# A change to a kernel

A Trainium2 kernel in Tile. Each change is traced through the code before it is run; then its result is given, and at the end why.

## The inputs

From the reference program:

~~~python
D_MODEL = 1024
BATCH = 1
SEQ = 512
DEPTH = 1
NSA_WIDTH = D_MODEL // 2
POOL_WIDTH = D_MODEL // 4
SGU_WIDTH = D_MODEL // 4
MIX_WIDTH = NSA_WIDTH + POOL_WIDTH + SGU_WIDTH
NSA_HEADS = 8
NSA_KV_GROUPS = 2
HEADS_PER_GROUP = NSA_HEADS // NSA_KV_GROUPS
HEAD_DIM = NSA_WIDTH // NSA_HEADS
KV_WIDTH = NSA_KV_GROUPS * HEAD_DIM
GATE_WIDTH = NSA_HEADS * 3
CMP_STRIDE = 16
CMP_LEN = 2 * CMP_STRIDE
CMP_HIDDEN = 2 * HEAD_DIM
SEL_BLOCK = 64
SEL_TOPK = 16
N_LOCAL_SEL = 2
SEL_RATIO = SEL_BLOCK // CMP_STRIDE
SEL_AGG = (1.0, 2.0, 2.0, 2.0, 1.0)
FORCE_SCORE = 1e9
WINDOW = 512
Q_BLOCK = 128
REL_BUCKETS = 32
REL_MAX_DIST = 1024
POOL_WINDOWS = (2, 4, 8, 16)
POOL_GROUPS = len(POOL_WINDOWS)
POOL_CH = POOL_WIDTH // POOL_GROUPS
SGU_GROUPS = 4
SGU_CH = SGU_WIDTH // SGU_GROUPS
SGU_CHUNK = 128
IN_WIDTHS = (NSA_WIDTH, KV_WIDTH, KV_WIDTH, KV_WIDTH, KV_WIDTH, KV_WIDTH, KV_WIDTH,
             GATE_WIDTH, POOL_WIDTH, SGU_WIDTH, SGU_WIDTH)
MEM_LEN = 256
def setup_inputs(seed: int = 0) -> dict:
    key = jax.random.key(seed)
    ks = iter(jax.random.split(key, 40))
    def nrm(shape, scale):
        return jax.random.normal(next(ks), shape, F32) * scale
    def gain(shape):
        return 1.0 + 0.1 * jax.random.normal(next(ks), shape, F32)
    L, D, H2 = DEPTH, D_MODEL, 2 * FFN_HIDDEN
    return {
        'x': nrm((BATCH, SEQ, D), 1.0),
        'mem': nrm((BATCH, MEM_LEN, D), 1.0),
        'rel_bias': nrm((REL_BUCKETS, NSA_HEADS), 0.2),
        'mix_norm_pre': gain((L, D)),
        'mix_norm_post': gain((L, D)),
        'w_in': nrm((L, D, IN_WIDTH), D ** -0.5),
        'cmp_pos': nrm((L, 2, CMP_LEN, HEAD_DIM), 0.1),
        'cmp_w1': nrm((L, 2, CMP_LEN, HEAD_DIM, CMP_HIDDEN), (CMP_LEN * HEAD_DIM) ** -0.5),
        'cmp_b1': nrm((L, 2, CMP_HIDDEN), 0.01),
        'cmp_w2': nrm((L, 2, CMP_HIDDEN, HEAD_DIM), CMP_HIDDEN ** -0.5),
        'cmp_b2': nrm((L, 2, HEAD_DIM), 0.01),
        'pool_w': nrm((L, POOL_GROUPS, POOL_CH, POOL_CH), POOL_CH ** -0.5),
        'pool_scale': gain((L, POOL_WIDTH)),
        'sgu_norm_g': gain((L, SGU_WIDTH)),
        'sgu_norm_b': nrm((L, SGU_WIDTH), 0.01),
        'sgu_w': nrm((L, SGU_GROUPS, SGU_CHUNK, SGU_CHUNK), SGU_CHUNK ** -0.5),
        'sgu_b': gain((L, SGU_GROUPS, SGU_CHUNK)),
        'w_out': nrm((L, MIX_WIDTH, D), MIX_WIDTH ** -0.5),
        'mem_norm_pre': gain((L, D)),
        'mem_norm_kv': gain((L, D)),
        'mem_norm_post': gain((L, D)),
        'w_mq': nrm((L, D, D), D ** -0.5),
        'w_mk': nrm((L, D, D), D ** -0.5),
        'w_mv': nrm((L, D, D), D ** -0.5),
        'w_mo': nrm((L, D, D), D ** -0.5),
        'ffn_norm_pre': gain((L, D)),
        'ffn_norm_post': gain((L, D)),
        'w_up': nrm((L, D, H2), D ** -0.5),
        'conv_w': nrm((L, CONV_WIDTH, H2), CONV_WIDTH ** -0.5),
        'conv_b': nrm((L, H2), 0.01),
        'w_down': nrm((L, FFN_HIDDEN, D), FFN_HIDDEN ** -0.5),
    }
def setup_inputs(seed=0):
    import zlib
    import numpy as np
    out = dict(_drawn_inputs(seed))
    spreads = {}
    factors = {'cmp_b1': 23.272, 'cmp_b2': 8.0, 'sgu_norm_b': 8.0, 'conv_b': 8.0}
    for name, (base, spread) in spreads.items():
        noise = np.random.default_rng([zlib.crc32(name.encode()), seed]).standard_normal(out[name].shape)
        drawn = base * np.exp(spread * noise) if base else spread * noise
        out[name] = __import__('jax').numpy.asarray(drawn.astype(out[name].dtype))
    for name, factor in factors.items():
        out[name] = (out[name] * factor).astype(out[name].dtype)
    return out
~~~

## The kernel

This version passes the check below. Parts that the changes do not touch are left out, as marked.

~~~python
import math
from contextlib import ExitStack
import numpy as np
import concourse.bass as bass
import concourse.tile as tile
from concourse import mybir
from concourse._compat import with_exitstack
F32 = mybir.dt.float32
F32R = mybir.dt.float32r
BF16 = mybir.dt.bfloat16
AF = mybir.ActivationFunctionType
OP = mybir.AluOpType
AX = mybir.AxisListType
PSUM = bass.MemoryType.PSUM
S, D, P = 512, 1024, 128
KT = D // P
TT = S // P
NH, HD = 8, 64
NCMP = S // 16 - 1
ML = 256
H2, FH = 5632, 2816
FT = FH // P
NBUCK = 32
XR = 640
EPS = 1e-6
BIG = 1e30
# ... lines 27 to 41 left out
def trunk_kernel(ctx, tc, x, mem, rel_bias, mix_norm_pre, mix_norm_post, w_in, cmp_pos, cmp_w1,
# ... lines 43 to 47 left out
    w_in, w_out, w_up, w_down = w_in[0], w_out[0], w_up[0], w_down[0]
    w_mq, w_mk, w_mv, w_mo = w_mq[0], w_mk[0], w_mv[0], w_mo[0]
    def pool_of(stack, name, bufs=1, **k):
        return stack.enter_context(tc.tile_pool(name=name, bufs=bufs, reuse_waits="tile", **k))
    def f(ap):
        return ap.bitcast(F32)
    def split(hi, lo, src, eng=None):
        lo_eng, hi_eng = eng if isinstance(eng, tuple) else (eng or nc.vector, None)
        return (nc.scalar.copy(hi, src) if hi_eng is None else hi_eng.tensor_copy(hi, src),
                lo_eng.tensor_tensor(lo, src, f(hi), OP.subtract))
# ... lines 58 to 62 left out
    def slot8(name, dt=F32):
        return mf.tile([P, 4, S], dt, name=name, tag="m8")
    def slot2(k, name, dt=F32):
        return mf.tile([P, S], dt, name=name, tag=f"m2{k}")
    def slot16(k, shape, name, dt=F32R):
        return rp.tile(shape, dt, name=name, tag=f"a{k}")
    ident = cst.tile([P, P], F32, name="ident")
    neghalf = cst.tile([P, 4], F32, name="neghalf")
    nc.vector.memset(neghalf, -0.5)
    tabA = cst.tile([P, P], F32, name="tabA")
    tabB = cst.tile([P, 89], F32, name="tabB")
    def small(name):
        return cst.tile([P, 4], F32, name=name, tag=name, bufs=4)
    def gain(dst, src):
        nc.sync.dma_start(dst, bass.AP(tensor=src.tensor, offset=src.offset, ap=[[0, P], [1, D]]))
        return dst
    def power(t, n):
        r = small("nr")[:, :n]
        nc.gpsimd.tensor_tensor(r, t, neghalf[:, :n], OP.pow)
        return r
    def norm_T(src, g, dst, i, junk, hn, pstile, parts=2):
        t = None
        for half in range(parts):
# ... lines 86 to 107 left out
    def post_first(o, g, y, junk):
        ss = small("ss")[:, 0:1]
        nc.scalar.activation(junk, o, AF.Square, accum_out=ss)
        t = small("nt2")[:, 0:1]
        nc.vector.tensor_scalar(t, ss, 1.0 / D, EPS, OP.mult, OP.add)
        nc.vector.tensor_tensor(y, o, g[:, 0:512], OP.mult)
        return t
    def post_second(o, g, y0, y1, t0, xs, junk, done=None):
        ss = small("s2")[:, 0:1]
        nc.scalar.activation(junk, o, AF.Square, accum_out=ss)
        nc.vector.tensor_tensor(y1, o, g[:, 512:1024], OP.mult)
        t = small("n2")[:, 0:1]
        nc.vector.scalar_tensor_tensor(t, ss, 1.0 / D, t0, OP.mult, OP.add)
        r = power(t, 1)
        for k, y in ((0, y0), (1, y1)):
            c = slice(k * 512, k * 512 + 512)
            nc.vector.scalar_tensor_tensor(xs[:, c], y, r, xs[:, c], OP.mult, OP.add)
            if done is not None:
                done(c)
    def raw_load(raw, parts, nk, half):
        ncol = sum(src.shape[1] for src in parts)
        rv = raw[:, :nk // 2 * ncol].rearrange("p (k c) -> p k c", k=nk // 2)
        c0 = 0
        for src in parts:
            w = src.shape[1]
            sr = src.rearrange("(k p) c -> p k c", p=P)
            nc.sync.dma_start(rv[:, :, c0:c0 + w], sr[:, half * nk // 2:(half + 1) * nk // 2, :])
            c0 += w
    def wload(parts, nk, ncol, pool=None, engs=(None, None), raws=None):
        pool = pool or wpool
        hi = pool.tile([P, 2048], F32R, name="wh")
        lo = pool.tile([P, 2048], F32R, name="wl")
        n = nk // 2 * ncol
        for half in range(2):
            raw = raws[half] if raws else wpool.tile([P, 1024], F32, name="wr", bufs=3)
            if not raws:
                raw_load(raw, parts, nk, half)
            split(hi[:, half * n:half * n + n], lo[:, half * n:half * n + n], raw[:, :n], engs[half])
        return (hi[:, :2 * n].rearrange("p (k c) -> p k c", k=nk),
                lo[:, :2 * n].rearrange("p (k c) -> p k c", k=nk))
    def mm3(o, lh, ll, rh, rl, first, last):
        nc.tensor.matmul(o, lh, rh, start=first, stop=False)
        nc.tensor.matmul(o, lh, rl, start=False, stop=False)
        nc.tensor.matmul(o, ll, rh, start=False, stop=last)
    def after(*insts):
        st = ExitStack()
        for i_ in insts:
            if i_ is not None:
                st.enter_context(tc.issue_after(i_.ins))
        return st
    FREE = (None,) * KT
    def chan(o, w, c0, act, h=None, pace=FREE):
        wh, wl = w
        ah, al = act
        hs = slice(None) if h is None else h
        for k in range(KT):
            with after(pace[k]):
                mm3(o, wh[:, k, c0:c0 + P], wl[:, k, c0:c0 + P], ah[:, hs, k, :], al[:, hs, k, :],
                    k == 0, k == KT - 1)
    def hv(o):
        return o.rearrange("p (h c) -> p h c", h=2)
    def chan_halves(jobs, act):
        for h in range(2):
            for o, w, c0 in jobs:
                chan(hv(o)[:, h], w, c0, act, h)
    def tokmm(o, act, i, w, kk, first, last, pace=FREE):
        h, c = i // 2, slice(i % 2 * P, i % 2 * P + P)
        for k in range(4):
            kt = kk * 4 + k
            with after(pace[k]):
                mm3(o, act[0][:, h, kt, c], act[1][:, h, kt, c], w[0][:, k, :], w[1][:, k, :],
                    first and k == 0, last and k == 3)
    def tokrow(o, act, i, ws, order, pace=FREE):
        for n, kk in enumerate(order):
            tokmm(o, act, i, ws[kk], kk, n == 0, n == 1, pace[n * 4:])
    def act_pair(pool, tag):
        return (pool.tile([P, 2, KT, 256], F32R, name=tag + "h", tag=tag + "h"),
                pool.tile([P, 2, KT, 256], F32R, name=tag + "l", tag=tag + "l"))
    mixn = slot8("mixn")
    mixs = [slot2(k, f"mixs{k}") for k in range(4)]
    hT = (slot16(0, [P, 2, KT, 256], "hTh"), slot16(1, [P, 2, KT, 256], "hTl"))
    with ExitStack() as at:
        att = pool_of(at, "att")
        ps = pool_of(at, "ps1", space=PSUM)
        def mm_tile():
            return ps.tile([P, S], F32, name="mm", tag="mm", bufs=2)
        def qk_tile(shape=(P, S)):
            return ps.tile(list(shape), F32, name="qk", tag="qk", bufs=3)
        def tp_tile():
            return ps.tile([P, 4, P], F32, name="tp", tag="tp", bufs=2)
        QA = [att.tile([P, 4, S], F32R, name=f"q{g}", tag=f"q{g}") for g in range(2)]
        Q = [QA[h // 4][:, h % 4, :] for h in range(NH)]
        KHL = [att.tile([P, 2, 2, S], F32R, name=f"khl{g}", tag=f"khl{g}") for g in range(2)]
        KH, KL = [k[:, 0] for k in KHL], [k[:, 1] for k in KHL]
        V = att.tile([P, TT, 2, 2, P], F32R, name="vall")
        KC = att.tile([P, 608], F32R, name="kc")
        CB = att.tile([P, NH, 32], F32, name="cb")
        scr2 = tc.dram_tile([NH, 16, XR // 16], F32, name="fscr2")
        VC = [att.tile([P, 4, P], F32R, name=f"vc{g}") for g in range(2)]
        G = att.tile([P, TT, 24], F32, name="gates")
        gx = att.tile([P, TT, 24], F32, name="gx")
        pc = att.tile([P, 2, 17], F32, name="pc")
        scr = tc.dram_tile([NH, XR], F32, name="fscr")
        with ExitStack() as p0:
            xp = pool_of(p0, "xp")
            xt = [xp.tile([P, D], F32, name=f"xt{i}") for i in range(TT)]
            grow = xp.tile([1, D], F32, name="grow")
            ones = xp.tile([1, P], F32, name="ones")
            nc.vector.memset(ones, 1.0)
            nc.scalar.dma_start(grow, mix_norm_pre)
            raws = [[xp.tile([P, D], F32, name=f"raw{a}{b}") for b in range(2)] for a in range(2)]
# ... lines 219 to 228 left out
            idi = xp.tile([P, P], mybir.dt.int32, name="idi")
            nc.gpsimd.iota(idi, pattern=[[1, P]], base=0, channel_multiplier=-1)
            nc.vector.tensor_scalar(ident, idi, 0.0, None, op0=OP.is_equal)
            junk = xp.tile([P, D], BF16, name="junk")
            gpre = [qk_tile(), ps.tile([P, S], F32, name="av", tag="av", bufs=1)]
            for half in range(2):
                nc.tensor.matmul(gpre[half], ones, grow[:, half * 512:half * 512 + 512], start=True, stop=True)
            def norm0(i):
                norm_T(xt[i], gpre, hT, i, junk,
                       lambda k: xp.tile([P, 512], F32, name="hn", tag="hn", bufs=2), tp_tile, 1)
            norm0(0)
            norm0(1)
            pl = (nc.gpsimd, nc.gpsimd)
            w_c = wload(c_parts, KT, 256, engs=pl, raws=raws[0])
            for i in range(2, TT):
                norm0(i)
            w_k = wload(k_parts, KT, 256, engs=pl, raws=raws[1])
            smA = xp.tile([P, P], F32, name="smA")
            smB = xp.tile([89, P], F32, name="smB")
# ... lines 248 to 257 left out
            oh = xp.tile([64, XR], F32, name="oh")
            q.dma_start(oh, onehot)
            q.dma_start(pc, pconst)
            rb = xp.tile([64, 32], F32, name="rb")
# ... lines 262 to 264 left out
            rbn = xp.tile([64, 32], F32, name="rbn")
            nc.vector.tensor_scalar(rbn[0:32], rb[0:32], -1.0, None, OP.mult)
            nc.vector.tensor_copy(rbn[32:64], rb[32:64])
            for tab, sm, n in ((tabA, smA, P), (tabB, smB, 89)):
                pt = tp_tile().rearrange("p a b -> p (a b)")
                nc.tensor.transpose(pt[:, :n], sm[:n, :], ident[:n, :n])
                nc.vector.tensor_copy(tab[:, :n], pt[:, :n])
            fs = xp.tile([32, XR], F32, name="fs")
            for a, b in ((0, 512), (512, XR)):
                pf = tp_tile().rearrange("p a b -> p (a b)")[:32, :b - a]
                nc.tensor.matmul(pf, rbn, oh[:, a:b], start=True, stop=True)
                nc.vector.tensor_copy(fs[:, a:b], pf)
            nc.gpsimd.dma_start(scr, fs[:NH])
            fs2 = xp.tile([32, 16, XR // 16], F32, name="fs2")
            nc.vector.tensor_copy(fs2.rearrange("p b k -> p k b"), fs.rearrange("p (k b) -> p k b", b=16))
            nc.gpsimd.dma_start(scr2, fs2[:NH])
            s2 = scr2 if isinstance(scr2, bass.AP) else scr2[:]
            for h in range(NH):
                nc.gpsimd.dma_start(CB[:, h, :], bass.AP(tensor=s2.tensor, offset=s2.offset + h * XR,
                                                       ap=[[1, 8], [XR // 16, 16], [1, 32]]))
            nc.vector.memset(f(KC), 0.0)
        def q_load(g, pool=None):
            return wload([w_in[:, g * 256:(g + 1) * 256]], KT, 256, pool,
                         engs=(None, None if g else nc.gpsimd))
        def q_proj(g, w, pace=FREE * 2):
            for t in range(2):
                o = mm_tile()
                chan(hv(o), w, t * P, hT, None, pace[t * KT:])
                for s in range(2):
                    qh = Q[g * 4 + t * 2 + s]
                    src = o[s * 64:(s + 1) * 64, :]
                    nc.scalar.activation(qh[0:64, :], src, AF.Copy, scale=-0.125)
                    nc.vector.scalar_tensor_tensor(qh[64:128, :], src, -0.125, f(qh[0:64, :]),
                                                   OP.mult, OP.subtract)
        with ExitStack() as p1:
            cp = pool_of(p1, "cp")
            jobs = [(mm_tile(), w_c, 0), (mm_tile(), w_c, P), (qk_tile(), w_k, 0), (qk_tile(), w_k, P)]
            chan_halves(jobs, hT)
            w_q = q_load(0, cp)
            bk = []
            for kind in range(2):
                o = jobs[kind][0]
                b = cp.tile([P, 16, 2, NCMP], F32, name=f"bk{kind}")
                bk.append(b)
                for g in range(2):
                    for par in range(2):
                        src = o[g * 64:(g + 1) * 64, :]
                        src = bass.AP(tensor=src.tensor, offset=src.offset + par,
                                      ap=[src.ap[0], [2, 16], [16, NCMP]])
                        pos = tabA[par * 64:(par + 1) * 64, kind * 16:kind * 16 + 16]
                        nc.vector.tensor_tensor(
                            b[par * 64:(par + 1) * 64, :, g, :], src,
                            pos[:, :, None].to_broadcast([64, 16, NCMP]), OP.add)
            for br in range(2):
                o = jobs[2 + br][0]
                for g in range(2):
                    src = o[g * 64:(g + 1) * 64, :]
                    for r in range(2):
                        nc.scalar.copy(KH[g][r * 64:r * 64 + 64, br, :], src)
                    for r in range(2):
                        rr = slice(r * 64, r * 64 + 64)
                        nc.vector.tensor_tensor(KL[g][rr, br, :], src, f(KH[g][rr, br, :]), OP.subtract)
            hid = []
            for kind in range(2):
                w1 = []
                w1s = cmp_w1[0, kind].rearrange("(m two) d e -> (two d) m e", two=2)
                for m in range(2):
                    t_ = cp.tile([P, 1024], F32, name=f"w1_{kind}{m}")
                    nc.sync.dma_start(t_.rearrange("p (m e) -> p m e", m=8), w1s[:, m * 8:m * 8 + 8, :])
                    w1.append(t_)
                po = mm_tile()[:, :2 * NCMP]
                for m in range(16):
                    nc.tensor.matmul(po, w1[m // 8][:, m % 8 * P:m % 8 * P + P],
# ... lines 338 to 341 left out
                if kind == 0:
                    h = cp.tile([P, 2, 32], F32, name="hk")
# ... lines 344 to 346 left out
                else:
                    for g in range(2):
                        h = cp.tile([P, 4, 32], F32, name=f"hv{g}")
# ... lines 350 to 354 left out
            w2k = cp.tile([P, P], F32, name="w2k")
            for j in range(2):
                nc.sync.dma_start(w2k[:, j * 64:(j + 1) * 64], cmp_w2[0, 0])
            w2v = cp.tile([P, 64], F32, name="w2v")
            nc.sync.dma_start(w2v, cmp_w2[0, 1])
            b2v = cp.tile([P, 64], F32, name="b2v")
            b2a = cmp_b2[0, 1:2, :]
            nc.sync.dma_start(b2v, bass.AP(tensor=b2a.tensor, offset=b2a.offset, ap=[[0, P], [1, 64]]))
            bm = cp.tile([P, 4], F32, name="bm")
            nc.vector.memset(bm, 0.0)
            for h in range(4):
                nc.vector.memset(bm[32 * h:32 * h + 32, h:h + 1], 1.0)
            po = mm_tile()[:, :64]
            nc.tensor.matmul(po, w2k, hid[0].rearrange("p g c -> p (g c)"), start=True, stop=True)
            kc = cp.tile([P, 2, 32], F32, name="kc")
            nc.vector.tensor_scalar(kc, po.rearrange("p (g c) -> p g c", g=2), tabB[:, 88:89], None, OP.add)
            for g in range(2):
                split(KC[:, 96 + 256 * g:128 + 256 * g], KC[:, 224 + 256 * g:256 + 256 * g], kc[:, g])
            for g in range(2):
                po = mm_tile()[:, :64]
                nc.tensor.matmul(po, hid[1 + g].rearrange("p h c -> p (h c)"), w2v, start=True, stop=True)
                vt = cp.tile([P, 64], F32, name=f"vt{g}")
                nc.vector.tensor_tensor(vt, po, b2v, OP.add)
                vb = cp.tile([P, 4, 64], F32, name=f"vb{g}")
                nc.vector.tensor_tensor(vb, vt[:, None, :].to_broadcast([P, 4, 64]),
                                        bm[:, :, None].to_broadcast([P, 4, 64]), OP.mult)
                split(VC[g][:, :, 0:64], VC[g][:, :, 64:128], vb)
            q_proj(0, w_q)
            ws = [wload([w_in[kk * 512:kk * 512 + 512, 896:1024],
                         w_in[kk * 512:kk * 512 + 512, 1152:1304]], 4, 280, engs=(nc.gpsimd, nc.gpsimd))
                  for kk in range(2)]
            for i in range(TT):
                o = mm_tile()
                tokrow(o[:, :280], hT, i, ws, (0, 1))
                src = o[:, :256].rearrange("p (b g d) -> p b g d", b=2, g=2)
                nc.scalar.copy(V[:, i, :, :, 0:64], src)
                nc.vector.tensor_tensor(V[:, i, :, :, 64:128], src, f(V[:, i, :, :, 0:64]), OP.subtract)
                nc.vector.tensor_copy(gx[:, i, :], o[:, 256:280])
            nc.scalar.activation(G, gx, AF.Exp, scale=-1.0)
            nc.vector.tensor_scalar(G, G, 1.0, None, OP.add)
            nc.vector.reciprocal(G.rearrange("p a b -> p (a b)"), G.rearrange("p a b -> p (a b)"))
        with ExitStack() as p2:
            pp = pool_of(p2, "pp", 2)
            GV = G.rearrange("p i (h b) -> p i h b", b=3)
            sa_ = scr if isinstance(scr, bass.AP) else scr[:]
            MT, PC = {}, {}
            def load_bias(g):
                for p_ in range(2):
                    m = pp.tile([P, 2, S], F32, name="mbias", tag="mbias", bufs=2)
                    nc.sync.dma_start(m, bass.AP(tensor=sa_.tensor, offset=sa_.offset + (4 * g + 2 * p_) * XR,
                                                 ap=[[1, P], [XR, 2], [1, S]]))
                    MT[g, p_] = m
            def cmp_attention(g):
                ct = qk_tile()
                for h in range(4):
                    for hl in range(2):
                        c0 = 256 * g + 128 * hl + 96 - 32 * h
                        nc.tensor.matmul(ct, KC[:, c0:c0 + P], Q[g * 4 + h],
                                         start=h + hl == 0, stop=h + hl == 4)
                sc = pp.tile([P, TT, 4, 32], F32, name="sc", bufs=1)
                cs = sc.rearrange("p i h c -> p (i h c)")
                nc.scalar.copy(cs, ct)
                pcs = qk_tile((P, TT, P))
                for i in range(TT):
                    nc.tensor.transpose(pcs[:, i, :], cs[:, i * P:(i + 1) * P], ident)
                pcs = pcs.rearrange("p i (h c) -> p i h c", h=4)
                nc.gpsimd.memset(sc, BIG)
                for i in range(TT):
                    n = min(8 * i + 7, NCMP)
                    mb = CB[:, g * 4:g * 4 + 4, 8 * i + 7 - n:8 * i + 7][:, :, ::-1]
                    nc.vector.tensor_tensor(sc[:, i, :, :n], pcs[:, i, :, :n], mb, OP.add)
                nm = pp.tile([P, 16], F32, name="nm")
                scf = sc.rearrange("p i h c -> p (i h) c")
                nc.vector.tensor_reduce(nm, scf, AX.X, OP.min)
                nc.vector.tensor_scalar(nm, nm, 1e29, None, OP.min)
                nc.vector.tensor_tensor(scf, scf, nm[:, :, None].to_broadcast([P, 16, 32]), OP.subtract)
                nc.scalar.activation(sc, sc, AF.Exp, scale=-1.0)
                sm = pp.tile([P, TT, 4], F32, name="sms")
                smf = sm.rearrange("p i h -> p (i h)")
                nc.vector.tensor_reduce(smf, scf, AX.X, OP.add)
                nc.vector.tensor_scalar(smf, smf, 1.0, None, OP.max)
                nc.vector.reciprocal(smf, smf)
                nc.vector.tensor_tensor(sm, sm, GV[:, :, g * 4:g * 4 + 4, 0], OP.mult)
                nc.vector.tensor_tensor(scf, scf, smf[:, :, None].to_broadcast([P, 16, 32]), OP.mult)
                pt = tp_tile()
                for i in range(TT):
                    nc.tensor.transpose(pt[:, i, :], sc[:, i].rearrange("p h c -> p (h c)"), ident)
                PC[g] = (pp.tile([P, TT, P], F32R, name="pch", tag="pch", bufs=1),
                         pp.tile([P, TT, P], F32R, name="pcl", tag="pcl", bufs=1))
                split(PC[g][0], PC[g][1], pt)
            steps, AV = [], {}
            def scores(i, g, hp):
                n = P * (i + 1)
                nm = pp.tile([P, 2, 2], F32, name="anm", bufs=3)
                sm = pp.tile([P, 2, 2], F32, name="asm", bufs=3)
                pr = []
                for h_ in range(2):
                    hh = g * 4 + hp * 2 + h_
                    lq = Q[hh][:, i * P:(i + 1) * P]
                    pb = pp.tile([P, 2, S], F32, name="pb", bufs=6)
                    pr.append(pb)
                    ob = []
                    if i < 2:
                        o = qk_tile((P, 2, n))
                        nc.tensor.matmul(o, lq, KH[g][:, :, :n], start=True, stop=False)
                        nc.tensor.matmul(o, lq, KL[g][:, :, :n], start=False, stop=True)
                        ob = [o[:, 0, :], o[:, 1, :]]
                    else:
                        for br in range(2):
                            o = qk_tile((P, n))
                            nc.tensor.matmul(o, lq, KH[g][:, br, :n], start=True, stop=False)
                            nc.tensor.matmul(o, lq, KL[g][:, br, :n], start=False, stop=True)
                            ob.append(o)
                    for br in range(2):
                        mb = MT[g, hp][:, h_, 0:n][:, ::-1]
                        nc.vector.tensor_tensor_reduce(pb[:, br, :n], ob[br], mb, 1.0, BIG,
                                                       OP.add, OP.min, accum_out=nm[:, h_, br:br + 1])
                        nc.scalar.activation(pb[:, br, :n], pb[:, br, :n], AF.Exp,
                                             bias=nm[:, h_, br:br + 1], scale=-1.0,
                                             accum_out=sm[:, h_, br:br + 1])
                smf = sm.rearrange("p h b -> p (h b)")
                nc.vector.tensor_scalar(smf, smf, 1.0, None, OP.max)
                nc.vector.reciprocal(smf, smf)
                for h_ in range(2):
                    hh = g * 4 + hp * 2 + h_
                    for br in range(2):
                        nc.gpsimd.tensor_scalar(pr[h_][:, br, :n], pr[h_][:, br, :n], sm[:, h_, br:br + 1],
                                                GV[:, i, hh, 1 + br:2 + br], OP.mult, OP.mult)
                return pr
            def values(i, g, hp, pr):
                if hp == 0:
                    AV[g] = ps.tile([P, 4, P], F32, name="av", tag="av", bufs=1)
                av = AV[g]
                for j in range(i + 1):
                    pt = tp_tile()
                    for br in range(2):
                        for h_ in range(2):
                            tr = nc.tensor.transpose(pt[:, br * 2 + h_, :],
                                                     pr[h_][:, br, j * P:(j + 1) * P], ident)
                    steps.append(tr)
                    th = pp.tile([P, 4 * P], F32R, name="pth")
                    tl = pp.tile([P, 4 * P], F32R, name="ptl")
                    split(th, tl, pt.rearrange("p h q -> p (h q)"))
                    ao = av[:, 2 * hp:2 * hp + 2, :]
                    for br in range(2):
                        lv = V[:, j, br, g, :]
                        c = slice(br * 256, br * 256 + 256)
                        nc.tensor.matmul(ao, lv, th[:, c], start=(hp == 0 and j == 0 and br == 0), stop=False,
                                         skip_group_check=True)
                        nc.tensor.matmul(ao, lv, tl[:, c], start=False, stop=False, skip_group_check=True)
                if hp == 0:
                    return
                for h in range(4):
                    for w_ in PC[g]:
                        nc.tensor.matmul(av[:, h, :], VC[g][:, h, :], w_[:, i, :], start=False,
                                         stop=(h == 3 and w_ is PC[g][1]), skip_group_check=True)
                at_ = pp.tile([P, 4, P], F32, name="avt", tag="avt", bufs=1)
                nc.scalar.copy(at_, av)
                for s in range(2):
                    nc.vector.tensor_tensor(mixn[s * 64:s * 64 + 64, 2 * g:2 * g + 2, i * P:(i + 1) * P],
                                            at_[0:64, s::2, :], at_[64:128, s::2, :], OP.add)
            def attention(i, g):
                for hp in range(2):
                    values(i, g, hp, scores(i, g, hp))
            def spread(a, b, n):
                at = [a + (b - a) * k / n for k in range(n)]
                return [steps[min(int(20 * u), len(steps) - 1)] if u > 0 else None for u in at]
            def tp4():
                return mm_tile().rearrange("p (a b) -> p a b", a=4)
            def q_one():
                q_proj(1, q_load(1), spread(0, 0.6, 16))
                load_bias(1)
            sp = pool_of(p2, "sp")
            sgg = sp.tile([P, 256], F32, name="sgg")
            sgb = sp.tile([P, 256], F32, name="sgb")
            wsg, wsT = [mixs[k].rearrange("p (h s) -> p h s", h=4) for k in (2, 3)]
            uv = sp.tile([P, TT, 512], F32, name="uv")
            vn = uv[:, :, 256:512]
            def sgu_ws():
                for t_, s_ in ((sgg, sgu_norm_g), (sgb, sgu_norm_b)):
                    nc.sync.dma_start(t_, bass.AP(tensor=s_.tensor, offset=s_.offset, ap=[[0, P], [1, 256]]))
                nc.sync.dma_start(wsg, sgu_w[0].rearrange("h t s -> t h s"))
                nc.gpsimd.affine_select(wsg, wsg, pattern=[[0, 4], [-1, P]], compare_op=OP.is_ge, fill=0.0,
                                        base=0, channel_multiplier=1)
                pt = tp_tile()
                for h in range(4):
                    nc.tensor.transpose(pt[:, h, :], wsg[:, h, :], ident)
                nc.scalar.copy(wsT, pt)
            def sgu_in():
                ws = [wload([w_in[kk * 512:kk * 512 + 512, 1560:2072]], 4, 512, engs=(None, nc.gpsimd))
                      for kk in range(2)]
                for i in range(TT):
                    o = mm_tile()
                    tokrow(o, hT, i, ws, (0, 1))
                    nc.scalar.copy(uv[:, i, :], o)
            def pool_in():
                w = wload([w_in[:, 1304:1560]], KT, 256, engs=(nc.gpsimd, nc.gpsimd))
                pace = spread(0.6, 1.0, 16)
                for t in range(2):
                    o = mm_tile()
                    chan(hv(o), w, t * P, hT, None, pace[t * KT:])
                    nc.scalar.copy(mixs[t], o)
            def sgu_gate():
                nc.scalar.activation(uv, uv, AF.Gelu_apprx_tanh)
                mv = sp.tile([P, TT, 2], F32, name="mv")
                st = sp.tile([P, TT, 6], F32, name="st")
# ... lines 561 to 563 left out
                vr = sp.tile([P, TT], F32, name="vr")
                nc.vector.tensor_scalar(vr, mv[:, :, 1], EPS, None, OP.add)
                rs = power(vr, TT)
                for i in range(TT):
                    nc.vector.tensor_scalar(vn[:, i, :], vn[:, i, :], mv[:, i, 0:1], rs[:, i:i + 1],
                                            OP.subtract, OP.mult)
                nc.gpsimd.tensor_tensor(vn, vn, sgg[:, None, :].to_broadcast([P, TT, 256]), OP.mult)
                nc.gpsimd.tensor_tensor(vn, vn, sgb[:, None, :].to_broadcast([P, TT, 256]), OP.add)
            def sgu_mix():
                for h in range(4):
                    ov = mm_tile()[:, :256].rearrange("p (n c) -> p n c", n=TT)
                    c = slice(h * 64, (h + 1) * 64)
                    nc.tensor.matmul(ov, wsT[:, h, :], vn[:, :, c], start=True, stop=True)
                    nc.vector.scalar_tensor_tensor(uv[:, :, c], ov, tabA[:, 36 + h:37 + h], uv[:, :, c],
                                                   OP.add, OP.mult)
                for c in range(2):
                    pt = tp4()
                    for i in range(TT):
                        nc.tensor.transpose(pt[:, i, :], uv[:, i, c * P:(c + 1) * P], ident)
                    nc.scalar.copy(mixs[2 + c], pt.rearrange("p a b -> p (a b)"))
            def pool_mix():
                pw = sp.tile([P, 2, P], F32, name="pw")
                nc.gpsimd.memset(pw, 0.0)
                for gi in range(4):
                    r = (gi % 2) * 64
                    nc.sync.dma_start(pw[r:r + 64, gi // 2, r:r + 64], pool_w[0, gi])
                sa, sb = [sp.tile([P, 16 + S], F32, name=n_) for n_ in ("sa", "sb")]
                for z in (sa, sb):
                    nc.gpsimd.memset(z[:, 0:16], 0.0)
                ptmp = sp.tile([P, 16], F32, name="ptmp")
                def shift_add(dst, a_, d, r):
                    nc.gpsimd.tensor_tensor(dst[r, 16:], a_[r, 16:], a_[r, 16 - d:16 + S - d], OP.add)
                hip = slice(64, P)
                allp = slice(0, P)
                for t in range(2):
                    pf = mixs[t]
                    nc.gpsimd.tensor_tensor(sa[:, 17:], pf[:, 1:], pf[:, :S - 1], OP.add)
                    nc.gpsimd.tensor_copy(sa[:, 16:17], pf[:, 0:1])
                    if t == 1:
                        shift_add(sb, sa, 2, allp)
                        shift_add(sa, sb, 4, allp)
                    shift_add(sb, sa, 8 if t else 2, hip)
                    nc.vector.tensor_copy(sa[hip, 16:], sb[hip, 16:])
                    nc.vector.tensor_tensor(ptmp, sa[:, 16:32], pc[:, t, 1:17], OP.mult)
                    nc.vector.tensor_tensor(sb[:, 16:32], ptmp, pf[:, 0:16], OP.subtract)
                    nc.vector.scalar_tensor_tensor(sb[:, 32:], sa[:, 32:], pc[:, t, 0:1], pf[:, 16:],
                                                   OP.mult, OP.subtract)
                    o = mm_tile()
                    nc.tensor.matmul(o, pw[:, t, :], sb[:, 16:], start=True, stop=True)
                    nc.scalar.activation(mixs[t], o, AF.Identity, scale=tabA[:, 34 + t:35 + t])
            def mem_rows():
                mt = att.tile([P, 2, D], F32, name="mt", tag="q0")
                gk = att.tile([P, 2, D], F32, name="gk", tag="khl0")
                gain(gk[:, 0], mem_norm_kv)
                for i in range(2):
                    nc.sync.dma_start(mt[:, i], mem[i * P:(i + 1) * P, :])
                    norm_T(mt[:, i], gk[:, 0], mn, i, gk[:, 1, 0:512],
                           lambda k: mt[:, i, k * 512:k * 512 + 512], tp4)
            mn2 = slot16(0, [P, 2, 1, KT, ML], "mn")
            km2 = slot16(1, [P, 2, KT, ML], "km")
            mn = (mn2[:, 0], mn2[:, 1])
            km = (km2[:, 0], km2[:, 1])
            def mem_keys():
                for c in range(4):
                    w = wload([w_mk[:, c * 256:(c + 1) * 256]], KT, 256, engs=(nc.gpsimd, None))
                    o = mm_tile()
                    for t in range(2):
                        chan(o[:, t * 256:(t + 1) * 256], w, t * P, mn, 0)
                    ov = o.rearrange("p (t m) -> p t m", t=2)
                    split(km[0][:, 2 * c:2 * c + 2, :], km[1][:, 2 * c:2 * c + 2, :], ov)
            load_bias(0)
            cmp_attention(0)
            attention(0, 0)
            attention(1, 0)
            attention(2, 0)
            attention(3, 0)
            sgu_in()
            q_one()
            cmp_attention(1)
            sgu_ws()
            pool_in()
            attention(0, 1)
            mem_rows()
            attention(1, 1)
            sgu_gate()
            attention(2, 1)
            attention(3, 1)
            pool_mix()
            sgu_mix()
            mem_keys()
    xpool = pool_of(ctx, "xpool")
    bact = pool_of(ctx, "bact")
    xt = [xpool.tile([P, D], F32, name=f"xr{i}") for i in range(TT)]
    for i in range(TT):
        nc.sync.dma_start(xt[i], x[i * P:(i + 1) * P, :])
    junk = xpool.tile([P, 512], BF16, name="junk2")
    ps = pool_of(ctx, "ps3", space=PSUM)
    def tb_tile():
        return ps.tile([P, 4, P], F32, name="tb", tag="tb", bufs=2)
    def mmb():
        return ps.tile([P, S], F32, name="mb", tag="mb", bufs=6)
    with ExitStack() as pm:
        gp = pool_of(pm, "gp")
        aact = pool_of(pm, "aact")
        def gtile(src):
            return gain(gp.tile([P, D], F32, name="gain", tag="gain", bufs=2), src)
        def mix_block(act, wsrc, gpo, gn, nxt, engs=(None, None)):
            ys = slot8("y")
            t0 = [None] * TT
            o4 = [mmb() for _ in range(TT)]
            for n, kk in enumerate((1, 0)):
                w = wload([wsrc[kk * 512:kk * 512 + 512, 0:512]], 4, 512, engs=engs)
                for i in range(TT):
                    tokmm(o4[i], act, i, w, kk, n == 0, n == 1)
            for i in range(TT):
                t0[i] = post_first(o4[i], gpo, ys[:, i, :], junk)
            ends = []
            with ExitStack() as px:
                wx = pool_of(px, "wx")
                ws_ = {kk: wload([wsrc[kk * 512:kk * 512 + 512, 512:1024]], 4, 512, wx if kk else None)
                       for kk in (1, 0)}
                for i in range(TT):
                    o = mmb()
                    prev = ends[i - 2][0] if i >= 2 else None
                    tokrow(o, act, i, ws_, (1, 0), FREE[:5] + (prev,) + FREE[:2])
                    post_second(o, gpo, ys[:, i, :], slot2(i % 2, "pn"), t0[i], xt[i], junk)
                    ends.append(norm_T(xt[i], gn, nxt, i, junk, lambda k: slot2(2 + k, "hn2"), tb_tile))
# ... lines 691 to 699 left out
        with ExitStack() as p3:
            mp = pool_of(p3, "mp")
            vmh = mp.tile([P, 2, D], F32R, name="vmh")
            vml = mp.tile([P, 2, D], F32R, name="vml")
            for half in range(2):
                ws = [wload([w_mv[kk * 512:kk * 512 + 512, half * 512:half * 512 + 512]], 4, 512)
                      for kk in range(2)]
                for i in range(2):
                    o = mmb()
                    tokrow(o, mn, i, ws, (0, 1))
                    c = slice(half * 512, half * 512 + 512)
                    split(vmh[:, i, c], vml[:, i, c], o)
            qmh, qml = act_pair(bact, "bact")
            def q_evac(o, ct):
                nc.scalar.activation(qmh[:, :, ct, :], hv(o), AF.Copy, scale=-1.0 / 16)
                nc.vector.scalar_tensor_tensor(qml[:, :, ct, :], hv(o), -1.0 / 16, f(qmh[:, :, ct, :]),
                                               OP.mult, OP.subtract)
            jobs = []
            for c in range(2):
                w = wload([w_mq[:, c * 256:(c + 1) * 256]], KT, 256)
                jobs += [(mmb(), w, 0), (mmb(), w, P)]
            chan_halves(jobs, h2)
            for ct, (o, _, _) in enumerate(jobs):
                q_evac(o, ct)
            for c in range(2, 4):
                w = wload([w_mq[:, c * 256:(c + 1) * 256]], KT, 256)
                for t in range(2):
                    o = mmb()
# ... lines 728 to 730 left out
            pball = slot16(0, [P, 4, 2, 2, ML], "pball", F32)
            units = [(half, hp) for half in range(2) for hp in range(2)]
            for u, (half, hp) in enumerate(units):
                pb = pball[:, u]
                nm = mp.tile([P, 2, 2], F32, name="mnm", tag="mnm", bufs=2)
                sm = mp.tile([P, 2, 2], F32, name="msm", tag="msm", bufs=2)
                for ii in range(2):
                    c = slice(ii * P, ii * P + P)
                    o = ps.tile([P, 2, ML], F32, name="mb", tag="mb", bufs=6)
                    for h_ in range(2):
                        for dt in range(2):
                            k = 2 * (hp * 2 + h_) + dt
                            mm3(o[:, h_, :], qmh[:, half, k, c], qml[:, half, k, c], km[0][:, k, :], km[1][:, k, :],
                                dt == 0, dt == 1)
                    nc.vector.tensor_reduce(nm[:, ii, :], o, AX.X, OP.min)
                    for h_ in range(2):
                        nc.scalar.activation(pb[:, ii, h_, :], o[:, h_, :], AF.Exp,
                                             bias=nm[:, ii, h_:h_ + 1], scale=-1.0,
                                             accum_out=sm[:, ii, h_:h_ + 1])
                    nc.vector.reciprocal(sm[:, ii, :], sm[:, ii, :])
                    for h_ in range(2):
                        nc.vector.tensor_scalar(pb[:, ii, h_, :], pb[:, ii, h_, :],
                                                                 sm[:, ii, h_:h_ + 1], None, OP.mult)
            for u, (half, hp) in enumerate(units):
                pb = pball[:, u]
                if u % 2:
                    pt4 = [slot2(k, "mpt", F32R) for k in range(4)]
                else:
                    p8 = slot8("mpt8", F32R)
                    pt4 = [p8[:, k, :] for k in range(4)]
# ... lines 761 to 766 left out
                for h_ in range(2):
                    h = hp * 2 + h_
                    o = ps.tile([P, 2, 256], F32, name="mb", tag="mb", bufs=6)
                    hc = slice(h_ * 256, h_ * 256 + 256)
# ... lines 771 to 779 left out
        wu = pool_of(rstack, "wu", 2, side="right")
        ends = mix_block(oT, w_mo, gtile(mem_norm_post), gtile(ffn_norm_pre), h3, (nc.gpsimd, nc.gpsimd))
    def post(o, a, nn):
        c = slot2(nn % 4, "cv")
        nc.scalar.activation(c, o, AF.Identity, bias=tabA[:, 40 + a:41 + a], scale=tabB[:, 44 + a:45 + a])
        nc.vector.scalar_tensor_tensor(c[:, 1:], o[:, :S - 1], tabB[:, a:a + 1], c[:, 1:], OP.mult, OP.add)
        nc.vector.scalar_tensor_tensor(c[:, 2:], o[:, :S - 2], tabA[:, 84 + a:85 + a], c[:, 2:],
                                       OP.mult, OP.add)
        return c
    def glu(cg, cvl, j):
        nc.scalar.activation(cg, cg, AF.Gelu_apprx_tanh)
        nc.vector.tensor_tensor(cvl, cg, cvl, OP.mult)
        split(gTh[:, j, :], gTl[:, j, :], cvl)
    def up_load(jp, b, pool=None):
        return wload([w_up[:, b * FH + jp * 256:b * FH + jp * 256 + 256]], KT, 256, pool)
# ... lines 795 to 804 left out
    gTh = fp.tile([P, FT, S], F32R, name="gTh")
    gTl = fp.tile([P, FT, S], F32R, name="gTl")
    gfin = gain(fp.tile([P, D], F32, name="gfin"), ffn_norm_post)
# ... lines 808 to 844 left out
_INS = ['x', 'mem', 'rel_bias', 'mix_norm_pre', 'mix_norm_post', 'w_in', 'cmp_pos', 'cmp_w1', 'cmp_b1',
# ... lines 846 to 848 left out
def kernel(**inputs):
# ... lines 850 to 853 left out
    def add(name, a):
        a = np.ascontiguousarray(a)
        arrays[f"in_{name}_dram"] = a
        args.append(nc.dram_tensor(f"in_{name}_dram", a.shape, mybir.dt.from_np(a.dtype),
                                   kind="ExternalInput").ap())
# ... lines 859 to 863 left out
    args.append(nc.dram_tensor("out_0_dram", (1, S, D), F32, kind="ExternalOutput").ap())
# ... lines 865 to 869 left out
~~~

## The check

Each version is built for the chip and then run in the instruction-level simulator with its race detector on. The run must end, and the outputs must be finite and agree with the reference within bounds. A version can fail by a data race, a semaphore race, a deadlock, NaN or inf, wrong values, a read of memory that it has not written, or a refusal by the build. The simulator fills memory that was never written with NaN and refuses most reads of bytes that still belong to an earlier tile. Tile gives a tile its slot at its first write; tiles of one tag take their slots in the order in which the code first writes them, while other ready work may be reordered; a deadlock over slots is found when the kernel is built. The race detector takes semaphore waits and drains, with what follows from them, as order. Queue order serves between TensorE's matmuls and transposes, except in the row-tile case below; on another engine it does not order a compute instruction's write after an earlier compute instruction's read, whatever the distance. It also counts as data races, when nothing orders them, two engines on one PSUM bank and 32-partition quadrant, reads included; two matmuls from different row tiles of one tiling mode into one bank and quadrant; and two Pool instructions in which different Q7 cores both read or both write the same 16 partitions, the cores being counted from each operand's start partition. A wait on an engine's compute instruction covers its earlier compute instructions. Most reads of SBUF or PSUM bytes last written under another tensor's name are refused, padding included.

## Change 1, to the kernel above

~~~diff
--- before.py
+++ after.py
@@ -380,19 +380,6 @@
                                         bm[:, :, None].to_broadcast([P, 4, 64]), OP.mult)
                 split(VC[g][:, :, 0:64], VC[g][:, :, 64:128], vb)
             q_proj(0, w_q)
-            ws = [wload([w_in[kk * 512:kk * 512 + 512, 896:1024],
-                         w_in[kk * 512:kk * 512 + 512, 1152:1304]], 4, 280, engs=(nc.gpsimd, nc.gpsimd))
-                  for kk in range(2)]
-            for i in range(TT):
-                o = mm_tile()
-                tokrow(o[:, :280], hT, i, ws, (0, 1))
-                src = o[:, :256].rearrange("p (b g d) -> p b g d", b=2, g=2)
-                nc.scalar.copy(V[:, i, :, :, 0:64], src)
-                nc.vector.tensor_tensor(V[:, i, :, :, 64:128], src, f(V[:, i, :, :, 0:64]), OP.subtract)
-                nc.vector.tensor_copy(gx[:, i, :], o[:, 256:280])
-            nc.scalar.activation(G, gx, AF.Exp, scale=-1.0)
-            nc.vector.tensor_scalar(G, G, 1.0, None, OP.add)
-            nc.vector.reciprocal(G.rearrange("p a b -> p (a b)"), G.rearrange("p a b -> p (a b)"))
         with ExitStack() as p2:
             pp = pool_of(p2, "pp", 2)
             GV = G.rearrange("p i (h b) -> p i h b", b=3)
@@ -442,6 +429,20 @@
                 PC[g] = (pp.tile([P, TT, P], F32R, name="pch", tag="pch", bufs=1),
                          pp.tile([P, TT, P], F32R, name="pcl", tag="pcl", bufs=1))
                 split(PC[g][0], PC[g][1], pt)
+            def v_proj():
+                ws = [wload([w_in[kk * 512:kk * 512 + 512, 896:1024],
+                             w_in[kk * 512:kk * 512 + 512, 1152:1304]], 4, 280, engs=(nc.gpsimd, nc.gpsimd))
+                      for kk in range(2)]
+                for i in range(TT):
+                    o = mm_tile()
+                    tokrow(o[:, :280], hT, i, ws, (0, 1))
+                    src = o[:, :256].rearrange("p (b g d) -> p b g d", b=2, g=2)
+                    nc.scalar.copy(V[:, i, :, :, 0:64], src)
+                    nc.vector.tensor_tensor(V[:, i, :, :, 64:128], src, f(V[:, i, :, :, 0:64]), OP.subtract)
+                    nc.vector.tensor_copy(gx[:, i, :], o[:, 256:280])
+                nc.scalar.activation(G, gx, AF.Exp, scale=-1.0)
+                nc.vector.tensor_scalar(G, G, 1.0, None, OP.add)
+                nc.vector.reciprocal(G.rearrange("p a b -> p (a b)"), G.rearrange("p a b -> p (a b)"))
             steps, AV = [], {}
             def scores(i, g, hp):
                 n = P * (i + 1)
@@ -513,17 +514,17 @@
                 for s in range(2):
                     nc.vector.tensor_tensor(mixn[s * 64:s * 64 + 64, 2 * g:2 * g + 2, i * P:(i + 1) * P],
                                             at_[0:64, s::2, :], at_[64:128, s::2, :], OP.add)
-            def attention(i, g):
+            def attention(i, g, ahead=None):
                 for hp in range(2):
-                    values(i, g, hp, scores(i, g, hp))
+                    pr = ahead.get((i, g, hp)) if ahead else None
+                    values(i, g, hp, pr or scores(i, g, hp))
             def spread(a, b, n):
                 at = [a + (b - a) * k / n for k in range(n)]
                 return [steps[min(int(20 * u), len(steps) - 1)] if u > 0 else None for u in at]
             def tp4():
                 return mm_tile().rearrange("p (a b) -> p a b", a=4)
             def q_one():
-                q_proj(1, q_load(1), spread(0, 0.6, 16))
-                load_bias(1)
+                q_proj(1, q_load(1))
             sp = pool_of(p2, "sp")
             sgg = sp.tile([P, 256], F32, name="sgg")
             sgb = sp.tile([P, 256], F32, name="sgb")
@@ -632,13 +633,16 @@
                     ov = o.rearrange("p (t m) -> p t m", t=2)
                     split(km[0][:, 2 * c:2 * c + 2, :], km[1][:, 2 * c:2 * c + 2, :], ov)
             load_bias(0)
+            ahead = {k: scores(*k) for k in ((0, 0, 0), (0, 0, 1), (1, 0, 0))}
             cmp_attention(0)
-            attention(0, 0)
-            attention(1, 0)
+            v_proj()
+            attention(0, 0, ahead)
+            attention(1, 0, ahead)
             attention(2, 0)
             attention(3, 0)
+            q_one()
             sgu_in()
-            q_one()
+            load_bias(1)
             cmp_attention(1)
             sgu_ws()
             pool_in()
~~~

### Trace

1. The diff, in its order.
 - Hunk 1 removes from `p1` the load of w_in columns 896:1024 and 1152:1304, four `tokrow` products into `mm` banks, the writes of `V` and `gx`, and the three instructions that write `G`.
 - Hunk 2 puts the same lines into `v_proj()`, defined inside `p2`. Tags touched: `wh`, `wl`, `wr`, `mm`. Tiles: `V`, `gx`, `G`.
 - Hunk 3 gives `attention` an `ahead` dictionary; a found entry replaces the call to `scores`. `q_one` loses its `spread(0, 0.6, 16)` pacing and its `load_bias(1)`.
 - Hunk 4 calls `scores` for (0,0,0), (0,0,1), (1,0,0) right after `load_bias(0)`, then `cmp_attention(0)`, then `v_proj()`. `q_one()` moves before `sgu_in()`, and `load_bias(1)` comes after `sgu_in()`.

2. The weight load in `v_proj`. `wload` takes `wh` and `wl` from `wpool`, which is not a pool of `p1`, so calling it from `p2` is legal by scope. Each `half` holds 2*280 = 560 columns of the 1024 in `wr`, and `hi` uses 1120 of 2048. The shapes are those of the removed block, and `hT` is untouched until `mn2` takes slot a0 in `mem_rows()`, well after `v_proj`, `q_one`, `sgu_in` and `pool_in` have read it. The slot question closes on the order of the calls: `mem_rows()` stands after `pool_in()`.

3. Readers of `V`. `values` reads `lv = V[:, j, br, g, :]`. Its first call comes from `attention(0, 0, ahead)`, after `v_proj()` in program order. For i = 0 it reads j = 0; for i = 3 it reads j = 0..3. All four i of `V` are written by `nc.scalar.copy(V[:, i, :, :, 0:64], src)` and the subtract into 64:128. `V` is written before it is read.

4. Readers of `G`. The writer is now `nc.scalar.activation(G, gx, AF.Exp, scale=-1.0)` in `v_proj`, followed by the add and the reciprocal in place. The view is `GV = G.rearrange("p i (h b) -> p i h b", b=3)`. Who reads it, and when? Two functions do. `scores` ends with `nc.gpsimd.tensor_scalar(pr[h_][:, br, :n], ..., sm[:, h_, br:br + 1], GV[:, i, hh, 1 + br:2 + br], OP.mult, OP.mult)`. `cmp_attention` has `nc.vector.tensor_tensor(sm, sm, GV[:, :, g * 4:g * 4 + 4, 0], OP.mult)`.

5. The trips by hand. The new line `ahead = {k: scores(*k) for k in ((0, 0, 0), (0, 0, 1), (1, 0, 0))}` evaluates `scores` at once. Call (0,0,0): n = 128, hh = 0 and 1, br = 0 and 1, so it reads G columns 1, 2, 4 and 5 at i = 0. Call (0,0,1): hh = 2, 3, columns 7, 8, 10, 11 at i = 0. Call (1,0,0): n = 256, columns 1, 2, 4, 5 at i = 1. Then `cmp_attention(0)` reads columns 0, 3, 6, 9 for all four i. Only afterwards is `v_proj()` traced. Is there an earlier printed writer of `G`? The tile is made by `G = att.tile([P, TT, 24], F32, name="gates")`, and the only printed writes are the three lines that moved. The omitted stretches in `p0` and `p1` cannot be read, but the old kernel needed no other writer, and nothing printed suggests one.

6. Could Tile put the later write before these reads? Dependencies follow the order in which the instructions are traced. A read traced first followed by a write makes the write wait for the read, so scheduling freedom can only preserve the wrong order. The twelve Pool multiplies and the Vector multiply therefore precede the Exp into `G`. With nothing written under the name `gates`, their scalar operand is unwritten storage. This is certain on every schedule.

7. What else in the early calls? `pb` has bufs=6; three calls take 3*2 = 6. `anm` and `asm` have bufs=3; three calls take three each. The seventh `pb` is asked for by `scores(1, 0, 1)`, when `values(0, 0, 0, pr)` has already been traced, so its release depends only on earlier work. `qk` has bufs=3 and each tile is consumed by the reduce within the call. No slot cycle follows from these counts.

8. The bias tiles. `load_bias(0)` writes `MT[0, 0]` and `MT[0, 1]` into both `mbias` slots, before the early calls. `load_bias(1)` now follows `attention(3, 0)`, the last reader of group 0, and precedes `attention(0, 1)`, the first reader of group 1. It also follows `sgu_in()`, which touches no bias. Early issue is bounded by the slots, so this place is sound.

9. `q_one()` without pace. `spread` only added order on the TensorE queue; `chan` with `FREE` gives `after(None)`, which adds nothing. Q of group 1 is written before `cmp_attention(1)` reads it. `pool_in` still calls `spread(0.6, 1.0, 16)`, and `steps` holds 2*(1+2+3+4) = 20 entries after group 0, so the indices 12..19 are within range.

10. `attention` with `ahead`. For (1,0,1), `ahead.get` gives None and `scores` runs at that place, after `v_proj`. A found `pr` is a nonempty list, so `pr or scores(...)` does not call twice. `PC[0]` exists before `values(0, 0, 1, ...)` because `cmp_attention(0)` precedes it. These parts close on the call order.

11. How the fault in step 5 shows itself. The first reader is the Pool multiply of (0,0,0), whose operand `GV[:, 0, 0, 1:2]` has never been written. The bytes are either NaN fill or left from an earlier tile in the same space, which the check refuses. If a NaN is let through, it passes into `pr` and `av` and then `mixn`. A tile whose slot comes with its first write may alternatively be stopped by the build when a read precedes it; the Trainium skill does not say how that is reported.

12. Weighing. The only certain fault is the reading of `G` before `v_proj` writes it, in three `scores` calls and in `cmp_attention(0)`. The remaining moves hold by their counts. The forecast is a read of unwritten memory, with NaN further on or a refusal by the build as the less likely labels.

Verdict before the run: it reads memory that it has not written, or goes out of bounds (chance of passing: 3 in 100).

### Result

The version read memory that it had not written, or went out of bounds.

~~~text
RuntimeError: Attempt to read data for sbuf tensor gates_97 (id: 26) accessed memory that's uninitialized
~~~

## Trying a fix

Step 5 found this fault: `gates_97` (id 26) in the message is the tile named "gates", `G`. The repair must write all of `G` before the first `scores` call; tracing `v_proj()` ahead of the `ahead` line also covers `cmp_attention(0)`.

~~~diff
--- before.py
+++ after.py
@@ -634,7 +634,7 @@
                     split(km[0][:, 2 * c:2 * c + 2, :], km[1][:, 2 * c:2 * c + 2, :], ov)
             load_bias(0)
+            v_proj()
             ahead = {k: scores(*k) for k in ((0, 0, 0), (0, 0, 1), (1, 0, 0))}
             cmp_attention(0)
-            v_proj()
             attention(0, 0, ahead)
             attention(1, 0, ahead)
~~~

The Exp, add and reciprocal that write `G` are now traced before every Pool multiply and the Vector multiply that read it, so Tile makes those reads wait. The early scores still precede `cmp_attention(0)`. The six `pb` slots hold exactly the three early calls, and `values(0, 0, 0, pr)` frees two before another call asks. No tile or space is added. A second fault hidden behind the first remains a small risk. Chance of passing: 90 in 100.

The patched version passed the check.

The run confirms that no read of `G` now precedes its writes; the patched version was not run on a chip. It cures the fault but gives up `v_proj()` behind the early scores and `cmp_attention(0)`. "must write all of `G` before the first `scores` call" is false: within `scores` only the trailing multiplies read `G`, so tracing them, and the Vector multiply of `cmp_attention(0)`, behind `v_proj()` is another place to mend.

## Why change 1 failed

The deciding rule is write before read in program order: Tile orders accesses as they are traced, so it cannot put a later write ahead of an earlier read. The order of the calls comes from the code. A chip would be harmed too (not run): by the code, the multiplies would use whatever bytes the slot held as gates. Before change 1, `G` was finished in `p1`, before `p2` began.

The trace in hindsight. Steps 4 to 6 decided it and hold: the readers of `G`, the three early calls, and the dependency that keeps the late write behind them. Only the word "scalar" in step 6 is wrong for the Vector multiply, which takes its part of `GV` as a tensor operand.

Step 5 left open whether an omitted stretch writes `G`, and the message answers that the bytes read were uninitialized. Step 11 left open NaN or a build refusal; the simulator stopped at the read instead. The place of the bias loads, the slot counts and the unpaced `q_one()`, cleared in steps 7 to 9, also stand in the patched version, which passed.

To carry over. When a change calls work earlier or moves a producer later, list every operand that the whole called function reads, trailing scale factors included, and check that each has its write traced before the instruction that reads it.
